# A change to a kernel

A Trainium2 kernel in Tile. Each change is traced through the code before it is run; then its result is given, and at the end why.

## The inputs

From the reference program:

~~~python
D_MODEL = 1024
BATCH = 1
SEQ = 2048
DEPTH = 1
EPS = 1e-6
CONV_WIDTH = 4
MIX_WIDTH = 2 * D_MODEL
ATT_HEAD_DIM = 64
ATT_WIDTH = MIX_WIDTH // 4
ATT_HEADS = ATT_WIDTH // ATT_HEAD_DIM
Q_BLOCK = 128
SSD_HEAD_DIM = 64
SSD_WIDTH = MIX_WIDTH // 2
SSD_HEADS = SSD_WIDTH // SSD_HEAD_DIM
SSD_GROUPS = 2
SSD_STATE = 128
SSD_CHUNK = 128
SSD_CONV_DIM = SSD_WIDTH + 2 * SSD_GROUPS * SSD_STATE
DT_MIN = 0.001
DT_MAX = 0.1
LRU_WIDTH = MIX_WIDTH // 4
LRU_BLOCKS = 8
LRU_BLOCK_DIM = LRU_WIDTH // LRU_BLOCKS
LRU_C = 8.0
IN_SIZES = (ATT_WIDTH, ATT_WIDTH, ATT_WIDTH, ATT_WIDTH, ATT_HEADS,
            SSD_WIDTH, SSD_CONV_DIM, SSD_HEADS,
            LRU_WIDTH, LRU_WIDTH)
D_IN = sum(IN_SIZES)
kernel_name = 'hymba_fox_ssd_rglru_hybrid'
_drawn_inputs = setup_inputs
def setup_inputs(seed: int = 0) -> dict:
    key = jax.random.key(seed)
    ks = jax.random.split(key, 24)
    f32 = jnp.float32
    L = DEPTH
    nrm = lambda k, s: jax.random.normal(k, s, f32)
    x = nrm(ks[0], (BATCH, SEQ, D_MODEL))
    norm_g = 1.0 + 0.05 * nrm(ks[1], (L, D_MODEL))
    w_in = nrm(ks[2], (L, D_MODEL, D_IN)) * D_MODEL ** -0.5
    q_norm_g = 1.0 + 0.05 * nrm(ks[3], (L, ATT_HEAD_DIM))
    k_norm_g = 1.0 + 0.05 * nrm(ks[4], (L, ATT_HEAD_DIM))
    forget_b = jax.random.uniform(ks[5], (L, ATT_HEADS), f32, minval=1.0, maxval=4.0)
    ssd_conv_w = nrm(ks[6], (L, CONV_WIDTH, SSD_CONV_DIM)) * CONV_WIDTH ** -0.5
    ssd_conv_b = 0.02 * nrm(ks[7], (L, SSD_CONV_DIM))
    dt0 = jnp.exp(jax.random.uniform(ks[8], (L, SSD_HEADS), f32) * (math.log(DT_MAX) - math.log(DT_MIN)) + math.log(DT_MIN))
    ssd_dt_bias = dt0 + jnp.log(-jnp.expm1(-dt0))
    ssd_a_log = jnp.log(jax.random.uniform(ks[9], (L, SSD_HEADS), f32, minval=1.0, maxval=16.0))
    ssd_d = 1.0 + 0.1 * nrm(ks[10], (L, SSD_HEADS))
    ssd_norm_g = 1.0 + 0.05 * nrm(ks[11], (L, SSD_WIDTH))
    lru_conv_w = nrm(ks[12], (L, CONV_WIDTH, LRU_WIDTH)) * CONV_WIDTH ** -0.5
    lru_conv_b = 0.02 * nrm(ks[13], (L, LRU_WIDTH))
    lru_w_a = nrm(ks[14], (L, LRU_BLOCKS, LRU_BLOCK_DIM, LRU_BLOCK_DIM)) * LRU_BLOCK_DIM ** -0.5
    lru_b_a = 0.02 * nrm(ks[15], (L, LRU_WIDTH))
    lru_w_x = nrm(ks[16], (L, LRU_BLOCKS, LRU_BLOCK_DIM, LRU_BLOCK_DIM)) * LRU_BLOCK_DIM ** -0.5
    lru_b_x = 0.02 * nrm(ks[17], (L, LRU_WIDTH))
    a_pow_c = jax.random.uniform(ks[18], (L, LRU_WIDTH), f32, minval=0.9, maxval=0.999)
    s = a_pow_c ** (1.0 / LRU_C)
    lru_lambda = jnp.log(s) - jnp.log1p(-s)
    w_out = nrm(ks[19], (L, MIX_WIDTH, D_MODEL)) * MIX_WIDTH ** -0.5
    return {'x': x, 'norm_g': norm_g, 'w_in': w_in, 'q_norm_g': q_norm_g, 'k_norm_g': k_norm_g,
            'forget_b': forget_b, 'ssd_conv_w': ssd_conv_w, 'ssd_conv_b': ssd_conv_b,
            'ssd_dt_bias': ssd_dt_bias, 'ssd_a_log': ssd_a_log, 'ssd_d': ssd_d,
            'ssd_norm_g': ssd_norm_g, 'lru_conv_w': lru_conv_w, 'lru_conv_b': lru_conv_b,
            'lru_w_a': lru_w_a, 'lru_b_a': lru_b_a, 'lru_w_x': lru_w_x, 'lru_b_x': lru_b_x,
            'lru_lambda': lru_lambda, 'w_out': w_out}
def setup_inputs(seed=0):
    import zlib
    import numpy as np
    out = dict(_drawn_inputs(seed))
    spreads = {}
    factors = {'q_norm_g': 8.0, 'k_norm_g': 8.0, 'ssd_conv_b': 3.497, 'lru_b_a': 64.0, 'lru_b_x': 52.417}
    for name, (base, spread) in spreads.items():
        noise = np.random.default_rng([zlib.crc32(name.encode()), seed]).standard_normal(out[name].shape)
        drawn = base * np.exp(spread * noise) if base else spread * noise
        out[name] = jnp.asarray(drawn.astype(out[name].dtype))
    for name, factor in factors.items():
        out[name] = (out[name] * factor).astype(out[name].dtype)
    return out
~~~

## The kernel

This version passes the check below. Parts that the changes do not touch are left out, as marked.

~~~python
from contextlib import ExitStack
import concourse.bass as bass
import concourse.tile as tile
from concourse import mybir
from concourse.masks import make_identity
from concourse._compat import with_exitstack
F32 = mybir.dt.float32
F32R = mybir.dt.float32r
I32 = mybir.dt.int32
BF16 = mybir.dt.bfloat16
AF = mybir.ActivationFunctionType
ALU = mybir.AluOpType
AX = mybir.AxisListType
PSUM = bass.MemoryType.PSUM
DRAM = bass.MemoryType.DRAM
P = 128
S = 2048
D = 1024
NT = S // P
KD = D // P
EPS = 1e-6
# ... lines 22 to 28 stand in the diff
HP = 700
AHEAD = 1
NDV = 3
UP, DOWN = (0, 1, 2, 3, 4, 5, 6, 7), (7, 6, 5, 4, 3, 2, 1, 0)
ORD = (DOWN,) + (UP,) * 6 + (DOWN,)
XB = 8
GM = 1
PB = (2, 3, 2, 1)
@with_exitstack
def hybrid_block(ctx, tc, x, norm_g, w_in, q_norm_g, k_norm_g, forget_b, ssd_conv_w, ssd_conv_b,
                 ssd_dt_bias, ssd_a_log, ssd_d, ssd_norm_g, lru_conv_w, lru_conv_b, lru_w_a,
                 lru_b_a, lru_w_x, lru_b_x, lru_lambda, w_out, out):
    nc = tc.nc
    def tpool(**kw):
        if kw.get("space") is not DRAM:
            kw["reuse_waits"] = "tile"
        return tc.tile_pool(**kw)
    V, A, G, T = nc.vector, nc.scalar, nc.gpsimd, nc.tensor
    dma = nc.sync.dma_start
# ... lines 48 to 51 left out
    cp = ctx.enter_context(tpool(name="const", bufs=1))
    am = ctx.enter_context(tpool(name="am", bufs=4))
# ... lines 54 to 56 left out
    qk_d = {(w, u, p): dram(f"{w}{u}_d{p}", [P, S])
# ... lines 58 to 65 left out
    acs_d = dram("acs_d", [NT, 16, P])
    c_d = dram("c_d", [8, NT, P])
# ... lines 68 to 70 left out
    def ctile(name, shape, dt=F32):
        return cp.tile(shape, dt, name=name, tag=name)
    ident = ctile("ident", [P, P])
    make_identity(nc, ident)
    ones = ctile("ones", [P, P])
    V.memset(ones, 1.0)
    tri = ctile("tri", [P, P])
    G.affine_select(out=tri, in_=ones, pattern=[[1, P]], compare_op=ALU.is_ge, fill=0.0,
                    base=0, channel_multiplier=-1)
    drow = ctile("drow", [P, 16])
    G.dma_start(drow, ssd_d[0:1, :].partition_broadcast(P))
    NV = 102
    cv = ctile("cv", [P, NV])
    ngc = ctile("ngc", [P, 8])
# ... lines 85 to 95 stand in the diff
        i1 = pool.tile([P, n], I32, name=f"{tag}_i", tag="rs_i")
        t = pool.tile([P, n], F32, name=f"{tag}_t", tag="rs_t")
        V.tensor_scalar(i1, v.bitcast(I32), 1, None, op0=ALU.logical_shift_right)
        V.tensor_scalar(y.bitcast(I32), i1, -1.0, float(0x5F3759DF), op0=ALU.mult, op1=ALU.add)
        for _ in range(3):
            V.tensor_tensor(t, y, v, op=ALU.mult)
            V.scalar_tensor_tensor(t, t, -0.5, y, op0=ALU.mult, op1=ALU.mult)
            V.scalar_tensor_tensor(y, t, 1.5, y, op0=ALU.add, op1=ALU.mult)
    def rsqrt1(pool, y, v, scale, tag):
        t = pool.tile([P, 1], F32, name=f"{tag}_t", tag="rs_t1")
        h = pool.tile([P, 1], F32, name=f"{tag}_h", tag="rs_h1")
        A.activation(t, v, AF.Sqrt, scale=scale, bias=eps)
        V.tensor_scalar(h, v, 0.5 * scale, 0.5 * EPS, op0=ALU.mult, op1=ALU.add)
        V.reciprocal(y, t)
        V.scalar_tensor_tensor(t, y, h, y, op0=ALU.mult, op1=ALU.mult)
        V.scalar_tensor_tensor(y, t, -1.5, y, op0=ALU.add, op1=ALU.mult)
    def softplus(pool, y, xin, shape, tag):
        def tmp(nm):
            return pool.tile(shape, F32, name=f"{tag}_{nm}", tag=f"sp_{nm}")
        ax, e, d, z2, p = tmp("a"), tmp("e"), tmp("d"), tmp("z"), tmp("p")
        V.scalar_tensor_tensor(ax, xin, -1.0, xin, op0=ALU.mult, op1=ALU.max)
        A.activation(e, ax, AF.Tanh, scale=1.0 / 16.0)
        V.tensor_scalar(d, e, 1.0, None, op0=ALU.add)
        V.reciprocal(d, d)
        V.tensor_scalar(e, e, -1.0, 1.0, op0=ALU.mult, op1=ALU.add)
        V.tensor_tensor(e, e, d, op=ALU.mult)
        for _ in range(3):
            V.tensor_tensor(e, e, e, op=ALU.mult)
        V.tensor_scalar(d, e, 2.0, None, op0=ALU.add)
        V.reciprocal(d, d)
        V.tensor_tensor(e, e, d, op=ALU.mult)
        V.tensor_tensor(z2, e, e, op=ALU.mult)
        V.tensor_scalar(p, z2, 1.0 / 19.0, None, op0=ALU.mult)
        for k in (17, 15, 13, 11, 9, 7, 5, 3):
            V.scalar_tensor_tensor(p, p, 1.0 / k, z2, op0=ALU.add, op1=ALU.mult)
        V.scalar_tensor_tensor(p, p, 1.0, e, op0=ALU.add, op1=ALU.mult)
        V.tensor_scalar(ax, xin, 0.0, None, op0=ALU.max)
        V.scalar_tensor_tensor(y, p, 2.0, ax, op0=ALU.mult, op1=ALU.add)
    pb = ExitStack()
    up = pb.enter_context(tpool(name="up", bufs=1))
    psY = pb.enter_context(tpool(name="psY", bufs=3, space=PSUM))
    pst = pb.enter_context(tpool(name="pst", bufs=2, space=PSUM))
    psj = pb.enter_context(tpool(name="psj", bufs=3, space=PSUM))
    wrp = pb.enter_context(tpool(name="wrp", bufs=4))
    wp = pb.enter_context(tpool(name="wp", bufs=NSL))
    uh, ul = [], []
    for tb in range(4):
        uh.append([up.tile([P, 512], F32R, name=f"uh{tb}_{k}", tag=f"uh{tb}_{k}")
                   for k in range(KD)])
# ... lines 145 to 151 stand in the diff
        wh, wl = [], []
        for k in range(KD):
            raw = rawp.tile([P, n], F32, name=f"wr{i}_{k}", tag="wr")
            h = wp.tile([P, n], F32R, name=f"wh{i}_{k}", tag="wh")
            l = wp.tile([P, n], F32R, name=f"wl{i}_{k}", tag="wl")
            o = 0
            for c, w in cols:
                dma(raw[:, o:o + w], w_in[k * P:(k + 1) * P, c:c + w])
                o += w
            A.copy(h, raw)
            eng.tensor_tensor(l, raw, h.bitcast(F32), op=ALU.subtract)
            wh.append(h)
            wl.append(l)
        return wh, wl, n
    rtx = ExitStack()
    rtp = rtx.enter_context(tpool(name="rtp", bufs=2, side="right"))
    with tpool(name="p0", bufs=2) as p0, tpool(name="p01", bufs=1) as p01, \
            tpool(name="px", bufs=XB) as px:
        xts = {}
        def load_x(t):
            xts[t] = px.tile([P, D], F32, name=f"xt{t}", tag="xt")
            dma(xts[t], xf[t * P:(t + 1) * P, :])
        ngr = p01.tile([8, P], F32, name="ngr")
        G.dma_start(ngr[0:8, :], norm_g[0].rearrange("(k p) -> k p", p=P))
# ... lines 176 to 199 left out
        for nm, src in (("qg", q_norm_g), ("kg", k_norm_g)):
# ... lines 201 to 207 left out
        def c1(name, i=0):
            j = CV[name] + i
            return cv[:, j:j + 1]
        def norm_x(tb):
            ss = p0.tile([P, 4], F32, name=f"ss{tb}", tag="ss")
            rs = p0.tile([P, 4], F32, name=f"rs{tb}", tag="rs")
            for i in range(4):
                t = tb * 4 + i
                sq = p01.tile([P, D], BF16, name=f"sq{t}", tag="sq")
# ... lines 217 to 232 left out
        for tb in range(4):
            if tb + AHEAD < 4:
                norm_x(tb + AHEAD)
            for k in range(KD):
                pt, tag = ((psY, "Y"), (pst, "pt"))[(tb * KD + k) % 5 % 2]
                pt = pt.tile([P, 512], F32, name=f"pu{tb}_{k}", tag=tag)
# ... lines 239 to 257 left out
    def proj_tok(w, t, name):
        wh, wl, n = w
        ps = psj.tile([P, 512], F32, name=name, tag="pj")
        h, l, sl = uh[t // 4], ul[t // 4], slice(t % 4 * P, t % 4 * P + P)
        for k in range(KD):
            T.matmul(ps[:, 0:n], h[k][:, sl], wh[k], start=(k == 0), stop=False)
            T.matmul(ps[:, 0:n], h[k][:, sl], wl[k], start=False, stop=False)
            T.matmul(ps[:, 0:n], l[k][:, sl], wh[k], start=False, stop=(k == KD - 1))
        return ps
    def proj_tok2(w, t2, name, space=None):
        wh, wl, n = w
        pp, tag = space or (psj, "pj")
        ps = pp.tile([P, 2, 256], F32, name=name, tag=tag)
        for i in range(2):
            t = t2 * 2 + i
            h, l, sl = uh[t // 4], ul[t // 4], slice(t % 4 * P, t % 4 * P + P)
            for k in range(KD):
                T.matmul(ps[:, i, :], h[k][:, sl], wh[k], start=(k == 0), stop=False)
                T.matmul(ps[:, i, :], h[k][:, sl], wl[k], start=False, stop=False)
                T.matmul(ps[:, i, :], l[k][:, sl], wh[k], start=False, stop=(k == KD - 1))
        return ps
    def proj_ch(w, m, tb, name):
        wh, wl, n = w
        ps = psj.tile([P, 512], F32, name=name, tag="pj")
        ms = slice(m * P, m * P + P)
        for k in range(KD):
            T.matmul(ps, wh[k][:, ms], uh[tb][k], start=(k == 0), stop=False)
# ... lines 285 to 297 stand in the diff
                       for i in range(2)]
            else:
                pss = [proj_tok2(w, t2, f"pvz{p}_{t2}")]
            m = 2 // len(pss)
            for j, ps in enumerate(pss):
                ii = slice(j * m, j * m + m)
                pv = ps[:, :, 0:P].rearrange("p i (h d) -> p i h d", d=64)
                A.activation(vs[:, ii, :, 0:64], pv, AF.Copy, scale=0.5)
                V.scalar_tensor_tensor(vs[:, ii, :, 64:128], pv, 0.5,
                                       vs[:, ii, :, 0:64].bitcast(F32), op0=ALU.mult,
                                       op1=ALU.subtract)
                th = (ap1 if p else pool).tile([P, m, P], F32, name=f"th{p}_{t2}_{j}",
                                               tag="sqq")
                A.activation(th, ps[:, :, P:2 * P], AF.Tanh, scale=0.5)
                V.scalar_tensor_tensor(zt[:, ii, :], th, 1.0, ps[:, :, P:2 * P], op0=ALU.add,
                                       op1=ALU.mult)
                if p == 0:
                    V.tensor_copy(etot[:, t2 * 2 + j, 0:8], ps[:, 0, 256:264])
                    V.tensor_copy(dt[:, t2 * 2 + j, :], ps[:, 0, 264:280])
            rr = slice(t2 * 256, t2 * 256 + 256)
            dma(v_d[p][rr].rearrange("(i p) h c -> p i (h c)", p=P),
                vs.bitcast(F32).rearrange("p i h c -> p i (h c)"))
            dma(za_d[p][rr, :].rearrange("(i p) c -> p i c", p=P), zt)
    def conv(pool, ps, prev, wname, bname, m, nm, ntile, acc, tag="", rtp=None):
# ... lines 322 to 327 left out
        A.activation(acc, rt[:, 3:515], AF.Identity, scale=c1(wname, 3 * ntile + m),
                     bias=c1(bname, m))
# ... lines 330 to 334 left out
    g0 = g0x.enter_context(tpool(name="g0", bufs=2))
    with tpool(name="cvp", bufs=2) as pool, tpool(name="cl", bufs=1) as cl:
        for gq in range(6):
# ... lines 338 to 344 left out
            w = weights([(C_X + gq * 256, 256)]) if gq else wx0
            prev = [None, None]
            for tb in range(4):
                for mm in range(2):
                    m = gq * 2 + mm
                    nm = f"x{m}_{tb}"
                    ps = proj_ch(w, mm, tb, f"px{nm}")
                    acc = pool.tile([P, 512], F32, name=f"acc{nm}", tag="acc")
                    prev[mm] = conv(pool, ps, prev[mm], "cw", "cb", m, nm, 12, acc, str(mm), rtp)
                    th = pool.tile([P, 512], F32, name=f"thx{nm}", tag="thx")
                    A.activation(th, acc, AF.Tanh)
                    V.scalar_tensor_tensor(acc, th, 1.0, acc, op0=ALU.add, op1=ALU.mult)
                    ts = slice(tb * 512, tb * 512 + 512)
                    if m >= 8:
                        dma((bt_d if m < 10 else ct_d)[m % 2][:, ts], acc)
                    if m < 10:
                        pt = pst.tile([P, 4, P], F32, name=f"ptx{nm}", tag="pt")
                        for i in range(4):
                            T.transpose(pt[:, i, :], acc[:, i * P:(i + 1) * P], ident)
                        st = pool.tile([P, 4, P], F32, name=f"st{nm}", tag="stx")
                        A.copy(st, pt)
                        if m < 8:
                            dst = xs_d[m // 4][ts, (m % 4) * P:(m % 4 + 1) * P]
                        else:
# ... lines 369 to 374 stand in the diff
        fgb = g1.tile([P, 8], F32, name="fgb")
        G.dma_start(dtb, ssd_dt_bias[0:1, :].partition_broadcast(P))
        G.dma_start(alg, ssd_a_log[0:1, :].partition_broadcast(P))
        G.dma_start(fgb, forget_b[0:1, :].partition_broadcast(P))
        xd = g1.tile([P, NT, 16], F32, name="xd")
        V.tensor_tensor(xd, dt, dtb.unsqueeze(1).broadcast_to([P, NT, 16]),
                        op=ALU.add)
        fx = g1.tile([P, NT, 8], F32, name="fx")
        V.tensor_tensor(fx, etot[:, :, 0:8], fgb.unsqueeze(1).broadcast_to([P, NT, 8]),
                        op=ALU.add)
        softplus(g1, dt.rearrange("p a b -> p (a b)"), xd.rearrange("p a b -> p (a b)"),
                 [P, 256], "spd")
        A.activation(alg, alg, AF.Exp)
        V.tensor_scalar(alg, alg, -1.0, None, op0=ALU.mult)
# ... lines 389 to 398 stand in the diff
        A.activation(etot.rearrange("p a b -> p (a b)"), pa[:, 0:256], AF.Exp)
        V.tensor_tensor(dec.rearrange("p a b -> p (a b)"), pa[:, 0:256], acs2,
                        op=ALU.subtract)
        A.activation(dec, dec, AF.Exp)
        V.tensor_tensor(dec, dec, dt, op=ALU.mult)
        ar = g1.tile([P, 2, P], F32, name="ar")
        for h in range(2):
            pq = psY.tile([P, 512], F32, name=f"par{h}", tag="Y")
            T.transpose(pq[:, 0:P], acs2[:, h * P:(h + 1) * P], ident)
            V.tensor_copy(ar[:, h, :], pq[:, 0:P])
        dma(acs_d.rearrange("(h c) e l -> (c e) h l", h=2), ar)
        fx2 = fx.rearrange("p a b -> p (a b)")
        V.tensor_scalar(fx2, fx2, -1.0, None, op0=ALU.mult)
        lf = g1.tile([P, P], F32, name="lf")
        softplus(g1, lf, fx2, [P, P], "spf")
        V.tensor_scalar(lf, lf, -1.0, None, op0=ALU.mult)
        pc = psY.tile([P, 512], F32, name="pc", tag="Y")
        T.matmul(pc[:, 0:P], tri, lf, start=True, stop=True)
        cc = g1.tile([P, NT, 8], F32, name="cc")
        V.tensor_copy(cc.rearrange("p a b -> p (a b)"), pc[:, 0:P])
        pc = psY.tile([P, 512], F32, name="pc2", tag="Y")
        T.matmul(pc[:, 0:P], ones, lf, start=True, stop=True)
        tt = g1.tile([P, NT, 8], F32, name="tt")
        V.tensor_copy(tt.rearrange("p a b -> p (a b)"), pc[:, 0:P])
        for t in range(1, NT):
            V.tensor_tensor(cc[:, t, :], cc[:, t, :], tt[:, t - 1, :], op=ALU.add)
            if t < NT - 1:
                V.tensor_tensor(tt[:, t, :], tt[:, t, :], tt[:, t - 1, :], op=ALU.add)
        pq = psY.tile([P, 512], F32, name="pct", tag="Y")
        T.transpose(pq[:, 0:P], cc.rearrange("p a b -> p (a b)"), ident)
        cr = g1.tile([P, P], F32, name="cr")
# ... lines 430 to 436 stand in the diff
        HB = 1024
        for m in range(4):
            w = weights([(C_XL + m * P, P), (C_ZL + m * P, P)], eng=G)
            prev = [None]
            for nm, src in (("a", lru_w_a), ("x", lru_w_x)):
                wh = lp1.tile([P, P], F32R, name=f"bdh{nm}{m}", tag=f"bdh{nm}")
                wl = lp1.tile([P, P], F32R, name=f"bdl{nm}{m}", tag=f"bdl{nm}")
                wt = lp1.tile([P, P], F32, name=f"bd{nm}{m}", tag="bd")
                G.memset(wt, 0.0)
                for b in range(2):
                    dma(wt[b * 64:b * 64 + 64, b * 64:b * 64 + 64], src[0, 2 * m + b])
                G.tensor_copy(wh, wt)
                G.tensor_tensor(wl, wt, wh.bitcast(F32), op=ALU.subtract)
                wbd[nm, m] = wh, wl
            XC, RA, MM, ZZ, xp = {}, {}, {}, {}, {}
            hcol = [None]
            def part(tb):
                return tb // 2, slice(tb % 2 * 512, tb % 2 * 512 + 512), f"l{m}_{tb}"
            def stage_x(tb):
                hb, sl, nm = part(tb)
                if tb % 2 == 0:
                    XC[hb] = pool.tile([P, HB], F32, name=f"XC{m}_{hb}", tag="XC")
                ps = proj_ch(w, 0, tb, f"pl{nm}")
                prev[0] = conv(pool, ps, prev[0], "lw", "lb", m, nm, 4, XC[hb][:, sl])
                xh = lxs.tile([P, 512], F32R, name=f"xh{nm}", tag="xh")
                xl = lxs.tile([P, 512], F32R, name=f"xl{nm}", tag="xl")
# ... lines 463 to 465 left out
            def stage_z(tb):
                hb, sl, nm = part(tb)
# ... lines 468 to 479 left out
            def stage_g(tb):
                hb, sl, nm = part(tb)
# ... lines 482 to 484 left out
                xc, ra, mm, zz = XC[hb], RA[hb], MM[hb], ZZ[hb]
                xh, xl = xp.pop(tb)
                def gate(k):
                    wh, wl = wbd[k, m]
                    pg = pst.tile([P, 512], F32, name=f"pg{k}{nm}", tag="pt")
# ... lines 490 to 501 left out
                t2 = pool.tile([P, 512], F32, name=f"tt{nm}", tag="t1")
# ... lines 503 to 511 left out
                V.tensor_tensor(xc, xc, mm, op=ALU.mult)
                V.tensor_tensor_scan(mm, ra, xc, 0.0 if hcol[0] is None else hcol[0],
                                     op0=ALU.mult, op1=ALU.add)
# ... lines 515 to 517 left out
                dma(lr_d[m][:, hb * HB:(hb + 1) * HB], zz)
            for st in LORD.split():
                {"x": stage_x, "z": stage_z, "g": stage_g}[st[0]](int(st[1]))
    with tpool(name="zp", bufs=2, side="right") as pool, tpool(name="g1", bufs=1, side="right") as g1:
        for gq in range(4):
            if gq == GM:
                gates(g1)
            w = weights([(C_ZS + gq * 256, 256)], eng=G if gq < 2 else V)
            for t2 in range(8):
                zt = pool.tile([P, 2, 256], F32, name=f"zs{gq}_{t2}", tag="zs")
                ps = proj_tok2(w, t2, f"pzs{gq}_{t2}", (pst, "pt") if t2 % 5 > 2 and gq == 0 else None)
                th = pool.tile([P, 2, 256], F32, name=f"thzs{gq}_{t2}", tag="thzs")
                A.activation(th, ps, AF.Tanh, scale=0.5)
                V.scalar_tensor_tensor(zt, th, 1.0, ps, op0=ALU.add, op1=ALU.mult)
                dst = zs_d[gq // 2][t2 * 256:(t2 + 1) * 256, (gq % 2) * 256:(gq % 2 + 1) * 256]
                dma(dst.rearrange("(i p) c -> p i c", p=P), zt)
    sx = ExitStack()
# ... lines 535 to 547 stand in the diff
        hs = slice(g * 8, g * 8 + 8)
        xs = s2.tile([P, 8, 64], F32, name=f"xs{u}", tag="xs")
        zz = s1.tile([P, 512], F32, name=f"zz{u}", tag="zz")
        bm = s2.tile([P, P], F32, name=f"bm{u}", tag="bm")
        bt = s2.tile([P, P], F32, name=f"bt{u}", tag="bt")
        ct = s2.tile([P, P], F32, name=f"ct{u}", tag="ct")
        dma(xs.rearrange("p h d -> p (h d)"), xs_d[g][tsl, :])
        dma(zz, zs_d[g][tsl, :])
        dma(bm, b_d[g][tsl, :])
        dma(bt, bt_d[g][:, tsl])
        dma(ct, ct_d[g][:, tsl])
        pc = psY.tile([P, 512], F32, name=f"cb{u}", tag="Y")
        T.matmul(pc[:, 0:P], bt, ct, start=True, stop=True)
        cbm = s1.tile([P, P], F32, name=f"cbm{u}", tag="cbm")
        V.tensor_tensor(cbm, pc[:, 0:P], tri, op=ALU.mult)
        xd = s1.tile([P, 8, 64], F32, name=f"xd{u}", tag="xd")
        G.tensor_tensor(xd, xs, dt[:, c, hs].unsqueeze(2).broadcast_to([P, 8, 64]), op=ALU.mult)
        if c < NT - 1:
            xe = s1.tile([P, 8, 64], F32, name=f"xe{u}", tag="xe")
            G.tensor_tensor(xe, xs, dec[:, c, hs].unsqueeze(2).broadcast_to([P, 8, 64]),
                            op=ALU.mult)
        py = psY.tile([P, 512], F32, name=f"py{u}", tag="Y")
        for q in range(2):
            qs = slice(g * 8 + q * 4, g * 8 + q * 4 + 4)
# ... lines 572 to 582 stand in the diff
        y = s2.tile([P, 8, 64], F32, name=f"y{u}", tag="y")
        y2 = y.rearrange("p h d -> p (h d)")
        G.tensor_tensor(xs, xs, drow[:, hs].unsqueeze(2).broadcast_to([P, 8, 64]), op=ALU.mult)
        V.tensor_tensor(y2, py, xs.rearrange("p h d -> p (h d)"), op=ALU.add)
        if state[g] is not None:
            po = psY.tile([P, 512], F32, name=f"po{u}", tag="Y")
            T.matmul(po, ct, state[g].rearrange("p h d -> p (h d)"), start=True, stop=True)
            yo = s1.tile([P, 8, 64], F32, name=f"yo{u}", tag="yo")
            V.tensor_tensor(yo, po.rearrange("p (h d) -> p h d", d=64),
                            eacs[:, c, hs].unsqueeze(2).broadcast_to([P, 8, 64]), op=ALU.mult)
# ... lines 593 to 614 stand in the diff
            else:
                st = state[g]
                G.tensor_tensor(st, st, etot[:, c, hs].unsqueeze(2).broadcast_to([P, 8, 64]),
                                op=ALU.mult)
                V.tensor_tensor(st.rearrange("p h d -> p (h d)"), st.rearrange("p h d -> p (h d)"),
                                pn, op=ALU.add)
            state[g] = st
        def store():
            pt = psY.tile([P, 4, P], F32, name=f"pty{u}", tag="Y")
            for i in range(4):
                T.transpose(pt[:, i, :], y2[:, i * P:(i + 1) * P], ident)
            yt = s1.tile([P, 4, P], F32, name=f"yt{u}", tag="yt")
            A.copy(yt, pt)
            dma(gt_d[g][:, :, tsl].rearrange("i p t -> p i t"), yt)
        return store
    store = None
    for c in range(NT):
        for g in range(2):
            nxt = ssd_unit(c, g)
            if store is not None:
# ... lines 635 to 641 stand in the diff
    heads = {}
    units = [(h, sb) for h in range(8) for sb in ORD[h]]
    def load_head(h):
        p, b = divmod(h, 2)
        hs = slice(b * 64, b * 64 + 64)
        pool = kvB if b else kvA
        kh = pool.tile([P, S], F32R, name=f"kh{h}", tag="kh")
        vv = pool.tile([P, NT, P], F32R, name=f"vv{h}", tag="vv")
        cb = pool.tile([P, S], F32, name=f"cb{h}", tag="cb")
        dma(cb, c_d[h:h + 1].rearrange("h t l -> h (t l)").partition_broadcast(P))
        dma(kh[0:64, :].bitcast(F32), qk_d["k", "h", p][hs, :])
        dma(kh[64:128, :].bitcast(F32), qk_d["k", "l", p][hs, :])
        dma(vv.bitcast(F32), v_d[p][:, b, :].rearrange("(t p) c -> p t c", p=P))
        heads[h] = [kh, vv, cb]
    def load_q(h, sb):
        p, b = divmod(h, 2)
        hs = slice(b * 64, b * 64 + 64)
        qh = kq.tile([P, 512], F32R, name=f"qh{h}_{sb}", tag="qh")
        ql = kq.tile([P, 512], F32R, name=f"ql{h}_{sb}", tag="ql")
        sb -= sb % 2
        qs = slice(sb * 256, sb * 256 + 512)
        for u in range(2):
# ... lines 664 to 701 stand in the diff
    pb.close()
    pcx = ExitStack()
    a4 = cx.enter_context(tpool(name="a4", bufs=4))
    o2 = cx.enter_context(tpool(name="o2", bufs=2))
    a2 = cx.enter_context(tpool(name="a2", bufs=2))
    a3 = cx.enter_context(tpool(name="a3", bufs=3))
    wo = cx.enter_context(tpool(name="wo", bufs=1))
    o1 = cx.enter_context(tpool(name="o1", bufs=1))
    kvB = cx.enter_context(tpool(name="kvB", bufs=1))
    psS = pcx.enter_context(tpool(name="psS", bufs=PB[0], space=PSUM))
    psT = pcx.enter_context(tpool(name="psT", bufs=PB[1], space=PSUM))
    psO = pcx.enter_context(tpool(name="psO", bufs=PB[2], space=PSUM))
    psP = pcx.enter_context(tpool(name="psP", bufs=PB[3], space=PSUM))
    def logits(h, sb):
# ... lines 716 to 718 left out
        def chunk(i, c0):
# ... lines 720 to 724 left out
            if c0 == 0:
                u["L"].append(a4.tile([P, S], F32, name=f"L{h}_{qt}", tag="L"))
# ... lines 727 to 730 left out
            if last:
                cm = a2.tile([P, 512], F32, name=f"cm{h}_{qt}", tag="cm")
                G.affine_select(out=cm[:, 0:w], in_=cc, pattern=[[-1, w]], compare_op=ALU.is_ge,
                                fill=-NEG, base=w - P, channel_multiplier=1)
                cc = cm[:, 0:w]
            qs = slice((sb % 2) * 256 + i * P, (sb % 2) * 256 + i * P + P)
# ... lines 737 to 760 left out
    def attend(h, sb, u, steps, fill):
# ... lines 762 to 767 left out
        po = psO.tile([P, 256], F32, name=f"O{h}_{sb}", tag="O")
# ... lines 769 to 777 left out
        for kp in range(sb + 1):
            pt = psT.tile([P, 2, 256], F32, name=f"T{h}_{sb}_{kp}", tag="T")
# ... lines 780 to 790 left out
            parts = [(slice(0, 2), slice(0, 256))] if not last else [
# ... lines 792 to 812 left out
        G.tensor_tensor(ats, ats, zg, op=ALU.mult)
# ... lines 814 to 816 left out
    def load_wo(ks):
        w = {}
        for j, k in enumerate(ks):
# ... lines 820 to 825 left out
            for n in range(2):
                cs = slice(n * 512, n * 512 + 512)
# ... lines 828 to 843 left out
    def sweep(w, psP, psX, parts, resid, dst, ts):
        ks = [k0 + i for _, k0 in parts for i in range(4)]
        def mix(t):
            tsl = slice(t * P, (t + 1) * P)
            mh = o2.tile([P, 8, P], F32R, name=f"mh{t}_{ks[0]}", tag="mh")
            ml = o2.tile([P, 8, P], F32R, name=f"ml{t}_{ks[0]}", tag="ml")
            for j, (kind, k0) in enumerate(parts):
                sl = slice(j * 4, j * 4 + 4)
                mt = o1.tile([P, 4, P], F32, name=f"mt{t}_{k0}", tag=f"mt{j}")
                if kind == "att":
                    dma(mt.rearrange("p i c -> p (i c)"), at_d[tsl, :])
                    src = psX.tile([P, 4, P], F32, name=f"px{t}_{k0}", tag="X")
                    for i in range(4):
                        T.transpose(src[:, i, :], mt[:, i, :], ident)
                    A.copy(mh[:, sl, :], src)
                    V.tensor_tensor(ml[:, sl, :], src, mh[:, sl, :].bitcast(F32), op=ALU.subtract)
                    continue
                if kind == "lru":
                    for m in range(4):
                        dma(mt[:, m, :], lr_d[m][:, tsl])
                else:
                    dma(mt, gt_d[kind][:, :, tsl].rearrange("i p t -> p i t"))
                A.copy(mh[:, sl, :], mt)
                G.tensor_tensor(ml[:, sl, :], mt, mh[:, sl, :].bitcast(F32), op=ALU.subtract)
            return mh, ml
        cur = mix(ts[0])
        for i, t in enumerate(ts):
# ... lines 871 to 889 stand in the diff
        for st in steps:
            st()
    w = load_wo(range(8, 16))
    filler = sweep(w, psP, None, ((1, 8), ("lru", 12)), xf, pt_d, range(NT))
    count = [0, 0]
    recent = []
# ... lines 896 to 904 stand in the diff
        nxt, steps = logits(*units[i + 1]) if i + 1 < len(units) else (None, [])
        attend(h, sb, cur, steps, fill)
        cur = nxt
    for _ in filler:
        pass
    pcx.close()
    psP2 = cx.enter_context(tpool(name="psP2", bufs=5, space=PSUM))
    psX = cx.enter_context(tpool(name="psX", bufs=3, space=PSUM))
    w = load_wo(list(range(4, 8)) + list(range(0, 4)))
    for _ in sweep(w, psP2, psX, ((0, 4), ("att", 0)), pt_d, of, range(NT - 1, -1, -1)):
        pass
    cx.close()
# ... lines 917 to 920 left out
def kernel(**inputs):
# ... lines 922 to 928 left out
    for name in _INS:
        a = _np.ascontiguousarray(inputs[name])
        arrays[f"in_{name}_dram"] = a
        args.append(nc.dram_tensor(f"in_{name}_dram", a.shape, _mybir.dt.from_np(a.dtype), kind="ExternalInput").ap())
    for i, (shape, dtype) in enumerate(_OUTS):
        dt = _mybir.dt.from_np(_np.dtype(dtype))
        args.append(nc.dram_tensor(f"out_{i}_dram", shape, dt, kind="ExternalOutput").ap())
# ... lines 936 to 940 left out
~~~

## The check

Each version is built for the chip and then run in the instruction-level simulator with its race detector on. The run must end, and the outputs must be finite and agree with the reference within bounds. A version can fail by a data race, a semaphore race, a deadlock, NaN or inf, wrong values, a read of memory that it has not written, or a refusal by the build. The simulator fills memory that was never written with NaN and refuses most reads of bytes that still belong to an earlier tile. Tile gives a tile its slot at its first write; tiles of one tag take their slots in the order in which the code first writes them, while other ready work may be reordered; a deadlock over slots is found when the kernel is built.

## Change 1, to the kernel above

~~~diff
--- before.py
+++ after.py
@@ -22,7 +22,9 @@
 C_Q, C_K, C_V, C_ZA, C_F, C_ZS, C_X, C_DT, C_XL, C_ZL = (
     0, 512, 1024, 1536, 2048, 2056, 3080, 4616, 4632, 5144)
 NEG = -1.0e30
-NSL = 11
+NSL = 10
+NQ = 4
+QB = 5
 ZPOOL = True
 LORD = "x0 x1 z0 g0 x2 z1 g1 x3 z2 z3 g2 g3"
 LAG = 4
@@ -85,11 +87,7 @@
     eps = ctile("eps", [P, 1])
     V.memset(eps, EPS)
     CV = {}
-    dt = ctile("dt", [P, NT, 16])
-    acs = ctile("acs", [P, NT, 16])
-    eacs = ctile("eacs", [P, NT, 16])
-    dec = ctile("dec", [P, NT, 16])
-    etot = ctile("etot", [P, NT, 16])
+    rsn = ctile("rsn", [P, NT, 2])
     lsp = ctile("lsp", [P, 4])
     nlsp = ctile("nlsp", [P, 4])
     def rsqrt(pool, y, v, n, tag):
@@ -145,7 +143,7 @@
         ul.append([up.tile([P, 512], F32R, name=f"ul{tb}_{k}", tag=f"ul{tb}_{k}")
                    for k in range(KD)])
     gcount = [0]
-    def weights(cols, rawp=wrp, eng=V):
+    def weights(cols, rawp=wrp, eng=V, wp=wp):
         n = sum(w for _, w in cols)
         i = gcount[0]
         gcount[0] += 1
@@ -285,13 +283,13 @@
             T.matmul(ps, wh[k][:, ms], ul[tb][k], start=False, stop=False)
             T.matmul(ps, wl[k][:, ms], uh[tb][k], start=False, stop=(k == KD - 1))
         return ps
-    def group_vz(pool, p):
+    def group_vz(pool, vpool, p):
         cols = [(C_V + p * P, P), (C_ZA + p * P, P)]
         if p == 0:
             cols += [(C_F, 8), (C_DT, 16)]
-        w = weights(cols)
+        w = weights(cols, *((gwr, V, gw) if p == 0 else ()))
         for t2 in range(8):
-            vs = pool.tile([P, 2, 2, P], F32R, name=f"vs{p}_{t2}", tag="qk")
+            vs = vpool.tile([P, 2, 2, P], F32R, name=f"vs{p}_{t2}", tag="qk")
             zt = pool.tile([P, 2, P], F32, name=f"zt{p}_{t2}", tag="zt")
             if p == 0:
                 pss = [proj_tok(w, t2 * 2 + i, f"pvz{p}_{t2 * 2 + i}")[:, 0:280].unsqueeze(1)
@@ -369,6 +367,10 @@
                             dst = b_d[m - 8][ts, :]
                         dma(dst.rearrange("(i p) c -> p i c", p=P), st)
     rtx.close()
+    sgx = ExitStack()
+    sg = sgx.enter_context(tpool(name="sg", bufs=1, side="right"))
+    dt, nacs, eacs, dec, etot = (sg.tile([P, NT, 16], F32, name=nm)
+                                 for nm in ("dt", "nacs", "eacs", "dec", "etot"))
     def gates(g1):
         dtb = g1.tile([P, 16], F32, name="dtb")
         alg = g1.tile([P, 16], F32, name="alg")
@@ -389,10 +391,12 @@
         adt2 = g1.tile([P, 256], F32, name="adt")
         adt = adt2.rearrange("p (a b) -> p a b", b=16)
         V.tensor_tensor(adt, dt, alg.unsqueeze(1).broadcast_to([P, NT, 16]), op=ALU.mult)
-        acs2 = acs.rearrange("p a b -> p (a b)")
+        acs2 = g1.tile([P, 256], F32, name="acs")
         pa = psY.tile([P, 512], F32, name="pacs", tag="Y")
         T.matmul(pa[:, 0:256], tri, adt2, start=True, stop=True)
         V.tensor_copy(acs2, pa[:, 0:256])
+        V.tensor_scalar(nacs.rearrange("p a b -> p (a b)"), pa[:, 0:256], -1.0, None,
+                        op0=ALU.mult)
         pa = psY.tile([P, 512], F32, name="ptot", tag="Y")
         T.matmul(pa[:, 0:256], ones, adt2, start=True, stop=True)
         A.activation(eacs.rearrange("p a b -> p (a b)"), acs2, AF.Exp)
@@ -430,7 +434,8 @@
         V.tensor_copy(cr, pq[:, 0:P])
         for t in range(NT):
             dma(c_d[:, t, :], cr[t * 8:(t + 1) * 8, :])
-    group_vz(g0, 0)
+    with tpool(name="gwr", bufs=4) as gwr, tpool(name="gw", bufs=8) as gw:
+        group_vz(g0, g0, 0)
     g0x.close()
     with tpool(name="lxs", bufs=2) as lxs, tpool(name="lp1", bufs=1) as lp1, tpool(name="lp", bufs=2) as pool:
         wbd = {}
@@ -535,13 +540,6 @@
     s1 = sx.enter_context(tpool(name="s1", bufs=1, side="right"))
     s2 = sx.enter_context(tpool(name="s2", bufs=2, side="right"))
     state = [None, None]
-    def split(src, h, l):
-        A.copy(h, src)
-        G.tensor_tensor(l, src, h.bitcast(F32), op=ALU.subtract)
-    def mm3(ps, st, mv):
-        T.matmul(ps, st[0], mv[0], start=True, stop=False)
-        T.matmul(ps, st[0], mv[1], start=False, stop=False)
-        T.matmul(ps, st[1], mv[0], start=False, stop=True)
     def ssd_unit(c, g):
         u = f"{c}_{g}"
         tsl = slice(c * P, (c + 1) * P)
@@ -572,11 +570,11 @@
             ab = s2.tile([P, 4, P], F32, name=f"ab{u}_{q}", tag="ab")
             dma(ab.rearrange("p h l -> p (h l)"),
                 acs_d[c:c + 1, qs, :].rearrange("c h l -> c (h l)").partition_broadcast(P))
-            G.tensor_tensor(ab, ab, acs[:, c, qs].unsqueeze(2).broadcast_to([P, 4, P]),
-                            op=ALU.subtract)
-            V.tensor_scalar(ab, ab, 0.0, None, op0=ALU.min)
-            A.activation(ab, ab, AF.Exp)
-            G.tensor_tensor(ab, ab, cbm.unsqueeze(1).broadcast_to([P, 4, P]), op=ALU.mult)
+            for e in range(4):
+                i = g * 8 + q * 4 + e
+                A.activation(ab[:, e, :], ab[:, e, :], AF.Exp, bias=nacs[:, c, i:i + 1])
+            V.scalar_tensor_tensor(ab, ab, 1.0, cbm.unsqueeze(1).broadcast_to([P, 4, P]),
+                                   op0=ALU.min, op1=ALU.mult)
             for e in range(4):
                 o = (q * 4 + e) * 64
                 T.matmul(py[:, o:o + 64], ab[:, e, :], xd[:, q * 4 + e, :], start=True, stop=True)
@@ -593,22 +591,10 @@
             V.tensor_tensor(y, y, yo, op=ALU.add)
         V.tensor_tensor(y2, y2, zz, op=ALU.mult)
         sq = s1.tile([P, 512], F32, name=f"sqy{u}", tag="yo")
-        ss = s2.tile([P, 1], F32, name=f"ss{u}", tag="ss")
-        rs = s2.tile([P, 1], F32, name=f"rs{u}", tag="rs")
-        A.activation(sq, y2, AF.Square, accum_out=ss)
-        V.tensor_scalar(ss, ss, 1.0 / 512.0, 4.0 * EPS, op0=ALU.mult, op1=ALU.add)
-        rsqrt(s2, rs, ss, 1, f"rg{u}")
-        A.activation(y2, y2, AF.Copy, scale=rs)
+        A.activation(sq, y2, AF.Square, accum_out=rsn[:, c, g:g + 1])
         if c < NT - 1:
             pn = psY.tile([P, 512], F32, name=f"pn{u}", tag="Y")
-            bh = s1.tile([P, P], F32R, name=f"bh{u}", tag="cbm")
-            bl = s2.tile([P, P], F32R, name=f"bl{u}", tag="bt")
-            split(bm, bh, bl)
-            xh = s1.tile([P, 512], F32R, name=f"xeh{u}", tag="xeh")
-            x2 = xe.rearrange("p h d -> p (h d)")
-            xl = s1.tile([P, 512], F32R, name=f"xel{u}", tag="xd")
-            split(x2, xh, xl)
-            mm3(pn, (bh, bl), (xh, xl))
+            T.matmul(pn, bm, xe.rearrange("p h d -> p (h d)"), start=True, stop=True)
             if state[g] is None:
                 st = s1.tile([P, 8, 64], F32, name=f"st{u}", tag=f"st{g}")
                 V.tensor_copy(st.rearrange("p h d -> p (h d)"), pn)
@@ -635,7 +621,13 @@
                 store()
             store = nxt
     store()
+    rs2 = rsn.rearrange("p a b -> p (a b)")
+    V.tensor_scalar(rs2, rs2, 1.0 / 512.0, 4.0 * EPS, op0=ALU.mult, op1=ALU.add)
+    rsv = s1.tile([P, NT * 2], F32, name="rsv")
+    V.tensor_copy(rsv, rs2)
+    rsqrt(s2, rs2, rsv, NT * 2, "rg")
     sx.close()
+    sgx.close()
     cx = ExitStack()
     kvA = cx.enter_context(tpool(name="kvA", bufs=1, side="right"))
     kq = cx.enter_context(tpool(name="kq", bufs=2, side="right"))
@@ -664,38 +656,48 @@
             dma(qh[u * 64:u * 64 + 64, :].bitcast(F32), qk_d["q", "h", p][hs, qs])
             dma(ql[u * 64:u * 64 + 64, :].bitcast(F32), qk_d["q", "l", p][hs, qs])
         heads[h][3:] = [qh, ql]
-    with tpool(name="ap", bufs=2) as pool, tpool(name="ap1", bufs=1) as ap1:
+    with tpool(name="ap", bufs=2) as pool, tpool(name="ap1", bufs=1) as ap1, \
+            tpool(name="qkp", bufs=QB) as qkp:
         for p in range(4):
             w = weights([(C_Q + p * P, P), (C_K + p * P, P)])
-            for t2 in range(8):
-                qk = pool.tile([P, 2, 256], F32, name=f"qk{p}_{t2}", tag="qk")
-                ss = pool.tile([P, 8], F32, name=f"sqk{p}_{t2}", tag="sqk")
-                rs = pool.tile([P, 8], F32, name=f"rqk{p}_{t2}", tag="rqk")
-                ps = proj_tok2(w, t2, f"pqk{p}_{t2}")
-                A.copy(qk, ps)
-                sq = ap1.tile([P, 2, 256], F32, name=f"sq{p}_{t2}", tag="sqq")
-                A.activation(sq, ps, AF.Square)
-                V.tensor_reduce(ss, sq.rearrange("p i (h d) -> p (i h) d", d=64), axis=AX.X,
-                                op=ALU.add)
-                V.tensor_scalar(ss, ss, 1.0 / 64.0, EPS, op0=ALU.mult, op1=ALU.add)
-                rsqrt(ap1, rs, ss, 8, f"rk{p}{t2}")
-                qv = qk.rearrange("p i (h d) -> p (i h) d", d=64)
-                V.tensor_tensor(qv, qv, rs.unsqueeze(2).broadcast_to([P, 8, 64]), op=ALU.mult)
-                pt = pst.tile([P, 2, 256], F32, name=f"ptq{p}_{t2}", tag="pt")
-                for j in range(2):
-                    for i in range(2):
-                        T.transpose(pt[:, j, i * P:(i + 1) * P], qk[:, i, j * P:(j + 1) * P], ident)
-                ts = slice(t2 * 256, (t2 + 1) * 256)
-                for j, (wn, gn) in enumerate((("q", "qg"), ("k", "kg"))):
-                    sh = pool.tile([P, 256], F32R, name=f"sth{p}_{t2}_{j}", tag="sth")
-                    sl = pool.tile([P, 256], F32R, name=f"stl{p}_{t2}_{j}", tag="stl")
-                    A.activation(sh, pt[:, j, :], AF.Copy, scale=c1(gn))
-                    V.scalar_tensor_tensor(sl, pt[:, j, :], c1(gn), sh.bitcast(F32), op0=ALU.mult,
-                                           op1=ALU.subtract)
-                    dma(qk_d[wn, "h", p][:, ts], sh.bitcast(F32))
-                    dma(qk_d[wn, "l", p][:, ts], sl.bitcast(F32))
+            for th in range(8 // NQ):
+                ss = pool.tile([P, NQ, 8], F32, name=f"sqk{p}_{th}", tag="sqk")
+                rs = pool.tile([P, NQ, 8], F32, name=f"rqk{p}_{th}", tag="rqk")
+                qks = []
+                for i in range(NQ):
+                    t2 = th * NQ + i
+                    qk = qkp.tile([P, 2, 256], F32, name=f"qk{p}_{t2}", tag="qk")
+                    qks.append(qk)
+                    ps = proj_tok2(w, t2, f"pqk{p}_{t2}")
+                    A.copy(qk, ps)
+                    sq = ap1.tile([P, 2, 256], F32, name=f"sq{p}_{t2}", tag="sqq")
+                    A.activation(sq, ps, AF.Square)
+                    V.tensor_reduce(ss[:, i, :], sq.rearrange("p i (h d) -> p (i h) d", d=64),
+                                    axis=AX.X, op=ALU.add)
+                s2_, r2_ = (z.rearrange("p a b -> p (a b)") for z in (ss, rs))
+                V.tensor_scalar(s2_, s2_, 1.0 / 64.0, EPS, op0=ALU.mult, op1=ALU.add)
+                rsqrt(ap1, r2_, s2_, NQ * 8, f"rk{p}{th}")
+                for i, qk in enumerate(qks):
+                    t2 = th * NQ + i
+                    qv = qk.rearrange("p i (h d) -> p (i h) d", d=64)
+                    V.tensor_tensor(qv, qv, rs[:, i, :].unsqueeze(2).broadcast_to([P, 8, 64]),
+                                    op=ALU.mult)
+                    pt = pst.tile([P, 2, 256], F32, name=f"ptq{p}_{t2}", tag="pt")
+                    for j in range(2):
+                        for i2 in range(2):
+                            T.transpose(pt[:, j, i2 * P:(i2 + 1) * P],
+                                        qk[:, i2, j * P:(j + 1) * P], ident)
+                    ts = slice(t2 * 256, (t2 + 1) * 256)
+                    for j, (wn, gn) in enumerate((("q", "qg"), ("k", "kg"))):
+                        sh = pool.tile([P, 256], F32R, name=f"sth{p}_{t2}_{j}", tag="sth")
+                        sl = pool.tile([P, 256], F32R, name=f"stl{p}_{t2}_{j}", tag="stl")
+                        A.activation(sh, pt[:, j, :], AF.Copy, scale=c1(gn))
+                        V.scalar_tensor_tensor(sl, pt[:, j, :], c1(gn), sh.bitcast(F32),
+                                               op0=ALU.mult, op1=ALU.subtract)
+                        dma(qk_d[wn, "h", p][:, ts], sh.bitcast(F32))
+                        dma(qk_d[wn, "l", p][:, ts], sl.bitcast(F32))
             if p > 0:
-                group_vz(pool, p)
+                group_vz(pool, qkp, p)
             if p == 2:
                 load_head(0)
                 load_q(*units[0])
@@ -871,19 +873,31 @@
             nxt = mix(ts[i + 1]) if i + 1 < NT else None
             tsl = slice(t * P, (t + 1) * P)
             mh, ml = cur
-            for n in range(2):
-                cs = slice(n * 512, n * 512 + 512)
-                xr = o2.tile([P, 512], F32, name=f"xr{t}_{n}_{ks[0]}", tag="xr")
-                dma(xr, resid[tsl, cs])
-                ps = psP.tile([P, 512], F32, name=f"po{t}_{n}_{ks[0]}", tag="P")
+            for n in range(4):
+                cs = slice(n * 256, n * 256 + 256)
+                if n % 2 == 0:
+                    xr = o2.tile([P, 512], F32, name=f"xr{t}_{n}_{ks[0]}", tag="xr")
+                    dma(xr, resid[tsl, n * 256:n * 256 + 512])
+                xc = xr[:, n % 2 * 256:n % 2 * 256 + 256]
+                ps = psP.tile([P, 2, 256], F32, name=f"po{t}_{n}_{ks[0]}", tag="P")
                 for j, k in enumerate(ks):
                     yield
                     h, l = w[k]
-                    T.matmul(ps, mh[:, j, :], h[:, cs], start=(j == 0), stop=False)
-                    T.matmul(ps, mh[:, j, :], l[:, cs], start=False, stop=False)
-                    T.matmul(ps, ml[:, j, :], h[:, cs], start=False, stop=(j == 7))
-                V.tensor_tensor(xr, xr, ps, op=ALU.add)
-                dma(dst[tsl, cs], xr)
+                    o = ps[:, j // 4, :]
+                    T.matmul(o, mh[:, j, :], h[:, cs], start=(j == 0), stop=False,
+                             skip_group_check=True)
+                    T.matmul(o, mh[:, j, :], l[:, cs], start=False, stop=False,
+                             skip_group_check=True)
+                    T.matmul(o, ml[:, j, :], h[:, cs], start=False, stop=(j % 4 == 3),
+                             skip_group_check=True)
+                for j, (kind, _) in enumerate(parts):
+                    if kind in (0, 1):
+                        V.scalar_tensor_tensor(xc, ps[:, j, :], rsn[:, t, kind:kind + 1], xc,
+                                               op0=ALU.mult, op1=ALU.add)
+                    else:
+                        V.tensor_tensor(xc, xc, ps[:, j, :], op=ALU.add)
+                if n % 2:
+                    dma(dst[tsl, n * 256 - 256:n * 256 + 256], xr)
             cur = nxt
     with tc.high_priority(offset=HP):
         cur, steps = logits(*units[0])
@@ -896,9 +910,9 @@
     def fill(ins):
         count[0] += 1
         recent.append(ins)
-        want = count[0] * 256 // 288
-        if want > count[1]:
-            count[1] = want
+        want = count[0] * 512 // 288
+        while want > count[1]:
+            count[1] += 1
             with tc.issue_after(recent[max(0, len(recent) - 1 - LAG)].ins):
                 next(filler, None)
     for i, (h, sb) in enumerate(units):
~~~

### Trace

1. Hunks in order.
- Constants: `NSL` 11 to 10 (slots of `wp`), new `NQ = 4`, `QB = 5`.
- Const tiles `dt, acs, eacs, dec, etot` leave `cp`; new `rsn` [P,16,2].
- `weights` takes a pool argument; `group_vz` takes `vpool` and, for p=0, `gwr`/`gw`.
- New right-side pool `sg` with `dt, nacs, eacs, dec, etot`.
- `gates`: `acs2` in `g1`; `nacs` = minus the cumulative sum, from `pa`.
- `gwr` (4), `gw` (8) wrap `group_vz(g0, g0, 0)`.
- `split`, `mm3` removed.
- Decay: subtract, min, Exp, mult becomes Exp with bias, then min and mult.
- Norm of `y2` reduced to a sum of squares in `rsn`; `pn` becomes one fp32 matmul.
- One `rsqrt` over `rsn` after the SSD loop.
- q/k loop batched by 4, `qk` in `qkp`.
- `sweep`: PSUM tile [P,2,256], four column blocks, `rsn` scaling.
- `fill`: 512 steps over 288 calls.

2. Who writes the `sg` tiles first? The pool opens before `group_vz(g0, g0, 0)`, which writes `etot[:, t2*2+j, 0:8]` and `dt[:, t2*2+j, :]` for indices 0 to 15. `gates` runs later at `gq == GM`, reads `dt` and `etot[:, :, 0:8]`, then writes all of `etot`, `dec`, `eacs`, `nacs`. `ssd_unit` reads them afterwards, and `sgx.close()` follows `sx.close()`. The remaining use of the old name `acs` in `ssd_unit` was the removed subtract. Each tile has its own name and one slot.

3. Slot counts. A `weights` call holds 8 live tiles per tag `wh` and `wl`; `wp` has 10 slots, `gw` has 8. The positional triple `(gwr, V, gw)` matches `rawp, eng, wp`; `gwr` and `gw` are bound at the call with p=0 and not evaluated for p>0. For `qk`: four tiles are written in the first inner loop and read in the second, after `rsqrt`; four live tiles fit in 5 slots. `vs` [P,2,2,128] is 2048 bytes per partition, the same as `qk` [P,2,256]. `ss`, `rs` have 2 slots with one live per `th`. No cycle appears. The SBUF total cannot be formed, since several tiles are left out.

4. q/k indices. For th=0, t2 runs 0..3; th=1 gives 4..7, with `ts` ending at 2048. `ss[:, i, :]` receives 8 sums, and `rs[:, i, :]` scales the same `qks[i]`. `rsqrt` gets n=32 with y=`r2_` distinct from v=`s2_`. The batch equals the former loop.

5. `nacs`. `V.tensor_copy` and `V.tensor_scalar` both read the first `pa` on VectorE, before the name is rebound to `ptot`. One PSUM input each, which is legal.

6. Decay arithmetic. `ab[p, h, l]` holds `acs[l]` broadcast over partitions; the bias adds `-acs[p]`. Before, `min(ab, 0)` came ahead of `Exp`, so the argument never exceeded 0. Now `A.activation(ab[:, e, :], ab[:, e, :], AF.Exp, bias=nacs[...])` sees `acs[l] - acs[p]` unclamped. `acs` is the cumulative sum of `dt * alg` with `alg = -exp(ssd_a_log)` negative, so it decreases along the chunk; for l < p the argument is positive, the sum of `dt*|a|` over positions l+1..p.

7. Does it overflow? fp32 exp overflows above about 88.7. At l=0, p=127 the sum has 127 terms, so a mean `dt*|a|` of 0.70 suffices. `dt` is softplus(bias + z), where z has unit variance (normalised input, weights scaled by `D_MODEL ** -0.5`), and bias is about ln(dt0). For small dt0 the mean is about 1.65*dt0; at dt0=0.1 softplus saturation lowers it to about 0.15. Overflow of the mean needs dt0=0.1 with a above 4.7, dt0=0.05 (mean about 0.078) with a above 9, dt0=0.03 (mean about 0.048) with a above 14.6. With dt0 log-uniform over a range of ln 100 = 4.6, the band 0.05 to 0.1 has probability 0.15 and there a qualifies about 62% of the time (0.093); the band 0.03 to 0.05 has probability 0.11 with about 28% (0.031). That is about 0.12 per head; spread across 16 chunks adds a little. Over 16 heads, 1 - 0.88^16 is about 0.87. An inf in `ab` is therefore likely.

8. Where does that inf go? The next instruction is `V.scalar_tensor_tensor(ab, ab, 1.0, cbm..., op0=ALU.min, op1=ALU.mult)`: min(inf, 1.0) = 1.0, times `cbm`, which is `pc * tri`. With `pattern=[[1, P]]`, `channel_multiplier=-1`, `is_ge`, `tri[p, l]` is 1 for l >= p and 0 otherwise, so the entries with l < p become 1.0 * 0 = 0. No NaN forms, and min(exp(x), 1) equals exp(min(x, 0)). The values reaching `py` are as before. The inf is nonetheless written to SBUF by ScalarE and read by VectorE as an operand, which is inf on the way. The Trainium skill does not say how the simulator treats a non-finite intermediate.

9. `rsn`. Each (c, g) column is written once by `accum_out=rsn[:, c, g:g + 1]`, 32 columns in all. `rs2` is scaled in place, copied to `rsv`, and `rsqrt(s2, rs2, rsv, 32)` writes y=`rs2` from v=`rsv`. `sq` shares tag `yo` with one slot; `yo` is last read by `V.tensor_tensor(y, y, yo)` before `sq` is written. `y2` is stored unscaled; the scale is per token, and in `sweep` tokens are the partitions of `ps`, so `rsn[:, t, kind]` restores it. First sweep: part 0 has kind 1, k 8..11, into `ps[:, 0, :]`; second sweep: kind 0, k 4..7. "lru" and "att" take the plain add.

10. `pn`. `bm` [128,128] and `xe` [128,512] are fp32 SBUF, the output is one bank, and `start=True` overwrites. `xe` exists under the same `c < NT - 1` condition.

11. Two groups in one bank. `ps` [P,2,256] fp32 is 2048 bytes, one bank. Only the first matmul of j=0 has `start=True`. The Trainium skill, "PSUM — Partial Sum Buffer", states that such a matmul clears the written-bits of the whole bank on the quadrants written, and that a later group on disjoint columns then overwrites at its first matmul. Here M=128 covers all quadrants; j=0..3 set columns 0..255; the first matmul of j=4 finds columns 256..511 clear and overwrites. That page also states that matmuls complete in program order. VectorE reads come after all 24 matmuls, and Tile orders them on the tile. `psP` keeps its own bank between yields.

12. `xr` and `fill`. n=0 loads columns 0:512, n=1 stores 0:512, n=2 loads 512:1024, n=3 stores 512:1024. Yields: 16*4*8 = 512, matching `512 // 288`; `for _ in filler` drains the rest.

13. Weighing. Slots, indices and PSUM flags close at steps 3, 4, 9 and 11. Risks remain in the unsummed SBUF space and the `start=False` opening of the second group. The one fault traced in printed lines is the unclamped `Exp`, which depends on data, not schedule, with about 87% likelihood, and is met in the SSD loop before the sweep. The outputs should stay finite through `min`, so a pass remains possible; the forecast is inf on the way.

Verdict before the run: it produces NaN or inf (chance of passing: 42 in 100).

### Result

The version produced NaN or inf.

~~~text
NonfiniteError: dt.float32@ab0_0_1_7530_set+256:[[512, 128], [1, 128]]_acted has 370 nonfinite elements, 2.25830078125%
~~~

## Trying a fix

Steps 6 and 7 found it: the unclamped `Exp` overflows for l < p. In `ab0_0_1`, offset 256 is 2 * 128, so c=0, g=0, q=1, e=2, head 6; the 370 nonfinite elements are 2.258% of 128 * 128. `min` comes too late.

~~~diff
--- before.py
+++ after.py
@@ -573,5 +573,7 @@
             for e in range(4):
                 i = g * 8 + q * 4 + e
-                A.activation(ab[:, e, :], ab[:, e, :], AF.Exp, bias=nacs[:, c, i:i + 1])
+                V.tensor_scalar(ab[:, e, :], ab[:, e, :], nacs[:, c, i:i + 1], 0.0,
+                                op0=ALU.add, op1=ALU.min)
+            A.activation(ab, ab, AF.Exp)
             V.scalar_tensor_tensor(ab, ab, 1.0, cbm.unsqueeze(1).broadcast_to([P, 4, P]),
                                    op0=ALU.min, op1=ALU.mult)
~~~

Every argument of `Exp` is now at most 0, so each result lies between 0 and about 1, and the masked product is unchanged. The patch adds no tile and no slot. The pointer scalar `nacs[:, c, i:i + 1]` with an immediate 0.0 is an operand form new in the SSD loop. What remains is a fault behind the first: the two PSUM groups in `sweep` or the deferred `rsn` scaling, both of which the trace found sound. Chance of passing: 86 in 100.

The patched version passed the check.

The pass confirms that the clamp ahead of `Exp` removes the overflow and that nothing behind it fails this check; the patched version was not run on a chip. It cures the fault. It gives up the subtraction folded into the bias: VectorE adds `nacs` and clamps, and one `Exp` waits for all four heads. The remaining `op0=ALU.min` against 1.0 is nearly idle, since the results are at most about 1.

## Why change 1 failed

The deciding rule comes from the message: a nonfinite activation output stops the run, whatever later lines do with it. Before the change, `V.tensor_scalar(ab, ab, 0.0, None, op0=ALU.min)` protected `Exp`.

By the code only the checker objects: `op0=ALU.min` against 1.0 caps the value, and the zeros of `tri` in `cbm` cancel it. The Trainium skill, "ScalarE activation tables: per-element evaluation and per-set limits", gives large inputs a saturation cubic; `min` caps a large result either way.

The trace in hindsight. Steps 6 and 7 decided it and hold: the unclamped argument, the 88.7 threshold and the estimate of 0.87 over 16 heads. Step 8 left open how the simulator treats a nonfinite intermediate: it stops at the activation output.

The build went through, which settles the unsummed SBUF space of step 3. The patched version keeps the `start=False` second group of step 11 and passes, so the simulator accepts it; for the chip it rests on the PSUM page. Step 9 (`load_wo`) and step 12 (the 288 calls) leaned on left-out lines. Step 7 estimated random draws and could not name head 6.

To carry over. When a change folds a subtraction into the bias of `Exp` and moves the clamp or causal mask behind it, compute the largest argument over all entries, the masked ones included, and compare it with 88.7. The simulator rejects inf at the activation output even if a later `min` removes it.
